# A change to a kernel

A Trainium2 kernel in raw Bass. Each change is traced through the code before it is run; then its result is given, and at the end why.

## The inputs

From the reference program:

~~~python
D_MODEL = 1024
BATCH = 1
SEQ = 256
DEPTH = 1
MIX_WIDTH = D_MODEL
SGU_GROUPS = 4
SGU_CH = D_MODEL // 8
SGU_WIDTH = SGU_GROUPS * SGU_CH
CHUNK = 128
DIFF_HEADS = 4
DIFF_QK_DIM = D_MODEL // 16
DIFF_V_DIM = 2 * DIFF_QK_DIM
DIFF_QK_WIDTH = DIFF_HEADS * 2 * DIFF_QK_DIM
DIFF_WIDTH = DIFF_HEADS * DIFF_V_DIM
Q_BLOCK = 128
IN_WIDTH = 2 * SGU_WIDTH + 2 * DIFF_QK_WIDTH + DIFF_WIDTH
MEM_LEN = 256
MEM_HEADS = 4
MEM_HEAD_DIM = D_MODEL // MEM_HEADS
MEM_WIDTH = MEM_HEADS * MEM_HEAD_DIM
N_GROUPS = 4
EXPERTS_PER_GROUP = 8
N_EXPERTS = N_GROUPS * EXPERTS_PER_GROUP
TOP_K = 2
D_EXPERT = D_MODEL // 2
EXPERT_BLOCK = 128
RMS_EPS = 1e-6
LN_EPS = 1e-5
N_MIXERS = 2
ATT_HEADS = 8
ATT_HEAD_DIM = D_MODEL // ATT_HEADS
MOBA_BLOCK = 256
MOBA_TOPK = 3
MOBA_QUERY_CHUNK = 32
MLSTM_HEADS = 8
MLSTM_DV = D_MODEL // MLSTM_HEADS
MLSTM_DQK = MLSTM_DV // 2
MLSTM_CHUNK = 64
GATE_SOFTCAP = 15.0
D_FF = 4 * D_MODEL
N_ATTN_LAYERS = (DEPTH + N_MIXERS - 1) // N_MIXERS
def setup_inputs(seed=0):
    out = dict(first_inputs(seed))
    for name, value in second_inputs(seed + 1).items():
        if name != "x":
            out[name + "_2"] = value
    return out
def setup_inputs(seed=0):
    import zlib
    import numpy as np
    out = dict(_drawn_inputs(seed))
    spreads = {}
    factors = {'sgu_ln_b': 3.914,
     'lambda_k1': 4.558,
     'lambda_q2': 4.616,
     'norm_xq': 2.844,
     'norm_mem': 3.618,
     'b_router_group': 50.016,
     'b_router_expert': 30.916,
     'norm_ffn': 3.055}
    for name, (base, spread) in spreads.items():
        noise = np.random.default_rng([zlib.crc32(name.encode()), seed]).standard_normal(out[name].shape)
        drawn = base * np.exp(spread * noise) if base else spread * noise
        out[name] = __import__('jax').numpy.asarray(drawn.astype(out[name].dtype))
    for name, factor in factors.items():
        out[name] = (out[name] * factor).astype(out[name].dtype)
    return out
~~~

## The kernel

This version passes the check below. Parts that the changes do not touch are left out, as marked.

~~~python
import math
import concourse.bass as bass
from concourse import mybir
F32 = mybir.dt.float32
I32 = mybir.dt.int32
F32R = mybir.dt.float32r
BF16 = mybir.dt.bfloat16
ALU = mybir.AluOpType
ACT = mybir.ActivationFunctionType
AX = mybir.AxisListType.X
P = 128
PIECE = 4096
UNIT = PIECE // 2
RING = 9
SLOTS = 64
TILE = 8192
# ... lines 17 to 19 left out
RMS_EPS = 1e-6
LN_EPS = 1e-5
class Count:
    def __init__(self, nc, name, order):
        self.sem = nc.alloc_semaphore(name)
        self.value = {}
        self.made = 0
        for key in order:
            self.value[key] = len(self.value) + 1
    def at(self, key):
        return self.sem, self.value[key]
    def inc(self, key):
        self.made += 1
        assert self.value[key] == self.made, key
        return self.sem, 1
# ... lines 35 to 38 left out
    def inc(self):
        self.made += 1
        return self.sem, 1
# ... lines 42 to 45 left out
        turn, kept, self.bank = list(range(8)), {}, {}
# ... lines 47 to 62 left out
    def freed(self, name):
        return self.free[self.bank[name]].at(name)
    def inc(self, name):
        return self.free[self.bank[name]].sem, 1
# ... lines 67 to 72 left out
    def inc(self, name):
        if name not in self.sems:
            self.sems[name] = self.nc.alloc_semaphore("load_" + name)
        return self.sems[name], 16
# ... lines 77 to 86 left out
    def at(self, name, experts):
        return self.sems[name], experts + self.AHEAD
    def inc(self, name):
        return self.sems[name], 1
# ... lines 91 to 102 left out
+vm0.0@6 +vm0.1@7 -vm0.0 -vm0.1 xqT00@2 xqT01@3 xqT10@0 xqT11@1 +vm1.0@4 +vm1.1@5 qm0@2 qm1@3
ms0@6 qm2@7 mt0@0 ms1@1 qm3@2 mo0@3 mt1@6 ms2@7 mo1@7 ms3@6 +om.0.0@0 +om.0.1@1 +om.1.0@2 +om.1.1@3 -vm1.0 -vm1.1
mt2@4 mt3@5 mo2@6 mo3@7 fT00@4 fT01@5 logT0@6 fT10@4 fT11@5 logits@6 logT1@7
-om.0.0 -om.0.1 -om.1.0 -om.1.1 +acc0@0 +acc1@1 +acc2@2 +acc3@3 ranks@5
"""
SECOND_BANKS = """
+z0@0 +z1@1 +z2@2 +z3@3 -z0 -z1 -z2 -z3
# ... lines 110 to 116 stand in the diff
    _, S, D = a["x"].shape
    NH = S // P
    KC = D // P
# ... lines 120 to 131 left out
    DFF = a["w_up_2"].shape[2]
    LAMBDA_INIT = 0.8 - 0.6 * math.exp(-0.3 * 0)
    assert (S, D, M, CHUNK, DE, KC, NH) == (256, 1024, 256, 128, 512, 8, 2)
    HALF = KC // 2
# ... lines 136 to 139 left out
    PE, DVE, SC, POOL, SP = nc.tensor, nc.vector, nc.scalar, nc.gpsimd, nc.sync
    at = -(-nc.sbuf_base // 32) * 32
    ring = nc.alloc_sbuf_tensor("ring", [P, RING * PIECE], F32)
    arena = [nc.alloc_sbuf_tensor(f"arena{i}", [P, 2048], F32) for i in range(7)]
# ... lines 144 to 149 stand in the diff
    ident = nc.alloc_sbuf_tensor("ident", [P, P], F32)
    ones = nc.alloc_sbuf_tensor("ones", [P, P], F32)
    alibi = nc.alloc_sbuf_tensor("alibi", [P, S], F32)
    iota = nc.alloc_sbuf_tensor("iota", [P, P], F32)
    gains = nc.alloc_sbuf_tensor("gains", [P, 6, KC], F32)
# ... lines 155 to 158 left out
    banks = [nc.alloc_psum_tensor(f"bank{i}", [P, 512], F32) for i in range(8)]
    def tok(t):
        return t[:, :].rearrange("p (h n) -> p h n", h=NH)
    def chunks(t):
        return t[:, :].rearrange("p (c t) -> p c t", t=S)
    X, XN, XT = tok(arena[0]), tok(arena[1]), chunks(arena[2])
# ... lines 165 to 173 left out
    lanes2, parts2 = pieces(3, 4, 5, 6), weight_parts("w2", slot_at(0))
# ... lines 175 to 194 left out
    NF = DFF // 256
# ... lines 196 to 208 left out
    def buffers(order, alone):
        of, before, held, turn = {}, {}, {}, 0
        for u in order:
            b = 2 if u in alone else turn % 2
            turn += u not in alone
            of[u], before[u], held[b] = b, alone.get(u, held.get(b)), u
        return of, before
    buffer1, buffer2 = buffers(order1, {"om3": "qm3"}), buffers(order2, {"o3": None})
# ... lines 217 to 224 left out
    row_high = Count(nc, "first_row_high", [f"{u}{c}" for u in ("v.0", "v.1") for c in range(3)])
    row_split = Count(nc, "first_row_split", [f"{u}{c}" for u in ("v.0", "v.1") for c in range(3)])
    early1 = Count(nc, "first_tokens0", [u for u in order1 if u[:2] in ("v.", "va", "ou", "vm", "om")])
# ... lines 228 to 233 stand in the diff
    squares = Count(nc, "squares", ("h0", "h1", "mem0", "mem1", "xq0", "xq1", "ffn0", "ffn1", "z0", "z1", "pre0", "pre1"))
    meansq = Count(nc, "mean_square", ("h0", "h1", "mem0", "mem1", "sgu", "o0", "o1", "xq0", "xq1", "ffn0", "ffn1",
# ... lines 236 to 246 stand in the diff
    heads = [f"d{u}" for u in range(8)] + [f"m{h}" for h in range(MH)] + [f"a{h}" for h in range(H2)]
    scored = Count(nc, "scored", heads)
    negmax = Count(nc, "negmax", heads)
# ... lines 250 to 273 left out
    G_MIX, G_XQ, G_MEM, G_FFN, G_PRE2, G_FFN2 = range(6)
# ... lines 275 to 288 left out
    xqT = [chunks(rounded("xqT_high", 2048, arena_at + 4 * TILE)), chunks(rounded("xqT_low", 2048, LOW1))]
# ... lines 290 to 308 left out
    def scratch(u):
        i = u % NSETS
        return arena[1][:, 512 * i:512 * (i + 1)]
# ... lines 312 to 314 left out
    def stat(tag, h):
        return small[:, {"h": 16, "mem": 88, "xq": 16, "ffn": 16, "pre": 20}[tag] + (1 if tag == "pre" else 2) * h:][:, 0:1]
# ... lines 317 to 336 left out
    def half_words(name, at_, n):
        return nc.alloc_sbuf_tensor_at(name, [P, n], BF16, offset=arena_at + 3 * TILE + 4 * at_)[:, :]
    tri16, ones16 = half_words("tri16", 1184, P), half_words("ones16", 1248, P)
    assigned = half_words("assigned", 1312, NH * NE).rearrange("p (h n) -> p h n", h=NH)
    def open_bank(plan, name):
        if before := plan.before(name):
            PE.wait_ge(*before)
        return banks[plan.bank[name]]
    def three(o, lhs, rhs, start, stop):
        (lh, ll), (rh, rl) = lhs, rhs
        PE.matmul(o, lh, rh, start=start, stop=False, skip_group_check=True)
        PE.matmul(o, lh, rl, start=False, stop=False, skip_group_check=True)
        return PE.matmul(o, ll, rh, start=False, stop=stop, skip_group_check=True)
    def features(u, plan, split, unit, parts, buffer, x, ready=()):
# ... lines 351 to 365 stand in the diff
        for h in halves:
            if ready:
                PE.wait_ge(*ready[h])
            for j, name in enumerate(into[h]):
                for c in range(n_rows):
                    f = first_row + c
                    if row_ready and h == halves[0]:
# ... lines 373 to 378 stand in the diff
        for h in halves:
            for r in ready[h]:
                PE.wait_ge(*r)
            for c4 in range(2):
                bank = open_bank(plan, f"{tag}{h}{c4}")
                for c in range(4):
                    last = PE.transpose(bank[:, c * P:(c + 1) * P], s[:, h, 4 * c4 + c, :], ident[:, :])
                last.then_inc(*turned.inc(f"{count_tag or tag}{h}{c4}"))
    def round_high(u, order, lanes, lane_sem, parts, buffer, high, unit):
        n = order.index(u)
        SC.wait_ge(lane_sem[n % len(lanes)], 16 * (n // len(lanes) + 1))
        if buffer[1][u]:
            SC.wait_ge(*unit.at(buffer[1][u]))
        SC.activation(parts[buffer[0][u]][0][:, :], lanes[n % len(lanes)], ACT.Copy).then_inc(*high.inc(u))
    def evacuate(plan, name, dst, scale=1.0, func=None):
        SC.activation(dst, banks[plan.bank[name]][:, :], func or ACT.Copy, scale=scale).then_inc(*plan.inc(name))
    def turned_highs(plan, tag, h, dst, gain, count_tag=None, groups=(0, 1)):
        for c4 in groups:
            name = f"{count_tag or tag}{h}{c4}"
            SC.wait_ge(*turned.at(name))
# ... lines 399 to 404 left out
    def square_sum(src, dump, name, s):
        SC.activation(dump, src, ACT.Square, scale=ROOT_D, accum_out=s).then_inc(*squares.inc(name))
    def scale_half(tag, h, dst, src):
        SC.wait_ge(*rstd.at(f"{tag}{h}"))
        SC.activation(dst[:, h, 512:1024], src[:, h, 512:1024], ACT.Copy, scale=stat(tag, h)).then_inc(*rows_s.inc(f"{tag}{h}"))
# ... lines 410 to 414 left out
    def turned_lows(plan, tag, h, dst, gain, count_tag=None, groups=(0, 1)):
        high, low = dst
        for c4 in groups:
            DVE.wait_ge(*t_high.at(f"{count_tag or tag}{h}{c4}"))
            for c in range(4):
                k = 4 * c4 + c
                o = slice(h * P, (h + 1) * P)
                last = DVE.scalar_tensor_tensor(
                    out=low[:, k, o], in0=banks[plan.bank[f"{tag}{h}{c4}"]][:, c * P:(c + 1) * P],
                    scalar=gains[:, gain, k:k + 1], in1=high[:, k, o].bitcast(F32), op0=ALU.mult, op1=ALU.subtract)
            last.then_inc(*plan.inc(f"{tag}{h}{c4}"))
    def mean_and_scale(tag, h, dst, src):
        name, r = f"{tag}{h}", stat(tag, h)
        DVE.wait_ge(*squares.at(name))
        DVE.tensor_scalar(r, r, RMS_EPS, None, ALU.add).then_inc(*meansq.inc(name))
        DVE.wait_ge(*rstd.at(name))
        DVE.tensor_scalar(dst[:, h, 0:512], src[:, h, 0:512], r, None, ALU.mult).then_inc(*rows_v.inc(name))
    def rsqrt(name, s):
        POOL.wait_ge(*meansq.at(name))
        POOL.tensor_tensor(s, s, minus_half[:, 0:s.shape[1]], ALU.pow).then_inc(*rstd.inc(name))
# ... lines 435 to 443 left out
    def first_sync():
        for h in range(NH):
            SP.dma_start(X[:, h, :], a["x"][0, h * P:(h + 1) * P, :]).then_inc(*loads.inc(f"x{h}"))
# ... lines 447 to 471 left out
        for n in range(2):
            w = (6 + 3 * n) % RING
            for i, src in enumerate((w_gate, w_up, w_down)):
# ... lines 475 to 478 left out
                else:
                    SP.wait_ge(*turned.at("memT11"))
                SP.dma_start(ring[:, (w + i) * PIECE:(w + i + 1) * PIECE], src[n]).then_inc(slot_sem[w + i], 16)
        SP.wait_ge(*unit1.at("om3"))
    def first_gpsimd():
        POOL.memset(ident[:, :], 0.0).then_inc(*consts.inc("zero"))
        POOL.memset(ones[:, :], 1.0).then_inc(*consts.inc("ones"))
        POOL.memset(minus_half, -0.5).then_inc(*consts.inc("half"))
        POOL.wait_ge(*consts.at("zero"))
        POOL.affine_select(out=ident[:, :], in_=ident[:, :], compare_op=ALU.not_equal, fill=1.0, base=0,
                           pattern=[[-1, P]], channel_multiplier=1).then_inc(*consts.inc("ident"))
# ... lines 490 to 492 left out
        POOL.affine_select(out=alibi[:, :], in_=alibi[:, :], compare_op=ALU.is_ge, fill=NEG, base=P,
                           pattern=[[-1, S]], channel_multiplier=1).then_inc(*consts.inc("alibi"))
# ... lines 495 to 501 left out
        for n in range(NH):
# ... lines 503 to 507 left out
            POOL.tensor_tensor(v[:, n, :], v[:, n, :], bc[:, 512:1024], ALU.add).then_inc(*vgain.inc(n))
# ... lines 509 to 524 left out
    def first_tensor():
        def f(u, x, ready=()):
            features(u, bank1, split1, unit1, parts1, buffer1, x, ready)
        def r(u, x, into, first_row, n_rows, closing, ready=None, halves=(0, 1)):
            rows(u, bank1, split1, unit1, early1, parts1, buffer1, x, into, first_row, n_rows, closing, ready, halves)
        def out_rows(tag, x, unit, ready=None, halves=(0, 1)):
            into = [[f"{tag}.{h}.{j}" for j in range(2)] for h in range(NH)]
# ... lines 532 to 539 left out
        def diff_scores(u):
            h, qb = divmod(u, NH)
            nk = (qb + 1) * P
# ... lines 543 to 579 left out
        def o_turn(qb):
# ... lines 581 to 584 left out
            last.then_inc(*turned.inc(f"oT{qb}"))
# ... lines 586 to 593 left out
        def logits_turned(h):
            PE.wait_ge(*bank1.freed(f"fT{h}0"))
            PE.wait_ge(*bank1.freed(f"fT{h}1"))
# ... lines 597 to 600 left out
            last.then_inc(*logits_mm.inc(f"turned{h}"))
        def logits_of(h):
            bank = open_bank(bank1, "logits") if h == 0 else banks[bank1.bank["logits"]]
            PE.wait_ge(*bank1.freed(f"logT{h}"))
            PE.transpose(bank[:, 64 * h:64 * h + NR], logT[:, h, :], ident[0:NR, 0:NR]).then_inc(*logits_mm.inc(f"logits{h}"))
# ... lines 606 to 614 left out
        def mem_apply(h):
            pT = scratch(h).rearrange("p (k q) -> p k q", q=S)
# ... lines 617 to 627 left out
        PE.wait_ge(*consts.at("ident"))
        turn(bank1, "hT", [(rows_v.at(f"h{h}"), rows_s.at(f"h{h}")) for h in range(NH)])
        open_pair("v")
        for half in range(2):
            u = f"v.{half}"
            rows(u, bank1, split1, unit1, early1, parts1, buffer1, hT, [["v.0"], ["v.1"]], 4 * half, 4, half == 1,
                 [bank1.freed(f"hT{h}{half}") for h in range(NH)],
                 row_ready=[row_split.at(f"{u}{c}") for c in range(3)] + [split1.at(u)])
# ... lines 636 to 640 left out
        bank = open_bank(bank1, "sguw")
        for g in range(GROUPS):
            last = PE.transpose(bank[:, g * P:(g + 1) * P], sgu_raw[:, g, :], ident[:, :])
        last.then_inc(*turned.inc("sguw"))
# ... lines 645 to 680 left out
        for unit in (2, 3):
            out_rows("out", mixedT, unit, [bank1.freed(f"oT{qb}") for qb in range(NH)])
        open_pair("vm0")
        for half in range(2):
            r(f"vm0.{half}", memT, [["vm0.0"], ["vm0.1"]], 4 * half, 4, half == 1)
# ... lines 686 to 694 stand in the diff
        f("qm2", xqT)
        mem_turn(0)
        mem_scores(1)
        f("qm3", xqT)
# ... lines 699 to 733 left out
        bank = open_bank(bank1, "ranks")
# ... lines 735 to 740 left out
    def first_scalar():
        def high(u):
            round_high(u, order1, lanes1, lane1_sem, parts1, buffer1, high1, unit1)
        def rows_high(u):
            n = order1.index(u)
            SC.wait_ge(lane1_sem[n], 16)
            for c in range(4):
                o = slice(512 * c, 512 * (c + 1))
                done = row_high.inc(f"{u}{c}") if c < 3 else high1.inc(u)
                SC.activation(parts1[buffer1[0][u]][0][:, o], lanes1[n][:, o], ACT.Copy).then_inc(*done)
# ... lines 751 to 753 left out
        def diff_exp(u):
            h, qb = divmod(u, NH)
            nk = (qb + 1) * P
# ... lines 757 to 763 left out
        def diff_turn_out(u):
            qb = u % NH
            SC.wait_ge(*probs_turned.at(f"d{u}"))
            SC.activation(scratch(u)[:, 256:256 + (qb + 1) * P], banks[bank1.bank[f"t{u}"]][:, 0:(qb + 1) * P],
                          ACT.Copy).then_inc(*bank1.inc(f"t{u}"))
        def o_copy(qb):
            SC.wait_ge(*applied.at(f"d{6 + qb}"))
            SC.activation(o_sb[qb].rearrange("p h n -> p (h n)"), banks[bank1.bank[f"O{qb}"]][:, :],
                          ACT.Copy).then_inc(*o_copied.inc(qb))
# ... lines 773 to 784 left out
        def mem_out(h):
            SC.wait_ge(*applied.at(f"m{h}"))
            SC.activation(flat(omT[0][:, 2 * h:2 * h + 2, :]), banks[bank1.bank[f"mo{h}"]][:, :],
                          ACT.Copy).then_inc(*head_high.inc(f"m{h}"))
        SC.dma_start(gains[:, G_MIX, :], a["norm_mix"]).then_inc(*loads.inc("gain_mix"))
        SC.wait_ge(*consts.at("ones"))
        SC.activation(small[:, 120:121], ones[:, 0:1], ACT.Square).then_inc(*own_s.inc())
# ... lines 792 to 825 left out
        SC.wait_ge(*turned.at("sguw"))
# ... lines 827 to 832 left out
        for n in range(NH):
            SC.wait_ge(*bank1.freed(f"g{n}"))
            SC.activation(mixedT[0][:, 0:4, n * P:(n + 1) * P], gated[n], ACT.Copy).then_inc(*sgu_high.inc(n))
# ... lines 836 to 860 left out
        for qb in range(NH):
            SC.wait_ge(*turned.at(f"oT{qb}"))
# ... lines 863 to 875 left out
        SC.wait_ge(*turned.at("oT1"))
# ... lines 877 to 889 left out
        SC.wait_ge(*turned.at("xqT11"))
# ... lines 891 to 913 left out
        SC.dma_start(wr, a["w_router"].rearrange("p (c n) -> p c n", c=KC)).then_inc(*loads.inc("router"))
# ... lines 915 to 918 left out
        def token_chunks(h):
            SC.wait_ge(*turned.at(f"fT{h}1"))
# ... lines 921 to 924 left out
            last.then_inc(*bank1.inc(f"fT{h}1"))
# ... lines 926 to 929 left out
        def token_rows(h):
            SC.wait_ge(*rstd.at(f"ffn{h}"))
            SC.activation(rows_high_low[0][:, h, :], X[:, h, :], ACT.Copy,
                          scale=stat("ffn", h)).then_inc(*rows_s.inc(f"ffn{h}"))
# ... lines 934 to 940 left out
        SC.activation(ones16, ones[:, :], ACT.Copy).then_inc(*rank_parts.inc("ones"))
# ... lines 942 to 946 left out
    def first_vector():
# ... lines 948 to 956 left out
        def diff_soft_a(u):
            h, qb = divmod(u, NH)
            nk = (qb + 1) * P
# ... lines 960 to 975 left out
        def diff_soft_b(u):
            nk = (u % NH + 1) * P
# ... lines 978 to 1178 left out
    def choose_experts():
        def wide(ap, n):
# ... lines 1181 to 1228 left out
        DVE.scalar_tensor_tensor(out=el2, in0=hot1, scalar=-3.0e38, in1=el, op0=ALU.mult, op1=ALU.add).then_inc(*own_v.inc())
# ... lines 1230 to 1247 left out
        DVE.scalar_tensor_tensor(out=place, in0=ranks[:, 0:2 * NE].rearrange("p (h n) -> p h n", h=NH), scalar=1.0,
                                 in1=assigned, op0=ALU.add, op1=ALU.mult).then_inc(*own_v.inc())
        DVE.wait_ge(*own_v.last())
    def weigh_choice():
        def wide(ap, n):
# ... lines 1253 to 1298 left out
    def gather(q, trio, p, buffer, bank, width=TRIO * SLOTS):
# ... lines 1300 to 1383 left out
    def build_onehots(q, e, width, buffer, places, pieces_read):
        DVE.wait_ge(*q.at("piece", pieces_read))
        wide = [P, NH, width, SLOTS]
# ... lines 1387 to 1390 left out
    def build_route(q, e, b, turned_):
        DVE.wait_ge(*q.at("turned", turned_))
# ... lines 1393 to 1400 left out
    def build_lone_route(q, e, turned_):
        DVE.wait_ge(*q.at("turned", turned_))
# ... lines 1403 to 1408 left out
    def xT_odd_out(q, trio, p, buffer, bank, gate_up_read, width=TRIO * SLOTS):
        DVE.wait_ge(*q.at("piece", NPIECES * trio + p + 1))
        DVE.wait_ge(*q.at("gate_up", gate_up_read))
        wide = [P, 2, width]
# ... lines 1413 to 1416 left out
    def routeT_out(q, turn_, b, o, scattered):
        DVE.wait_ge(*q.at("turned", turn_ + 1))
        DVE.wait_ge(*q.at("scattered", scattered))
        DVE.tensor_reduce(SLOT_WEIGHT[:, b, o:o + 1], MISC[:, 0:NH * P], AX, ALU.add).then_inc(*q.inc("slot_weight"))
# ... lines 1421 to 1488 left out
    def tensor_begin():
        for h in range(NH):
            PE.wait_ge(*rows_s.at(f"ffn{h}"))
# ... lines 1492 to 1547 left out
    round_high("v0.0", order2, lanes2, lane2_sem, parts2, buffer2, high2, unit2)
    y_high_out(q, NE - 1, LAST % 3, 1, NE, LAST)
    round_high("v0.1", order2, lanes2, lane2_sem, parts2, buffer2, high2, unit2)
# ... lines 1551 to 1555 left out
    def load_second(u):
        n = order2.index(u)
        if n >= len(lanes2):
            SP.wait_ge(*split2.at(order2[n - len(lanes2)]))
# ... lines 1560 to 1616 left out
    with nc.If(spill > 0):
        for engine in engines:
            engine.wait_ge(*q.at("scattered", NE // 2))
        for m in range(passes):
# ... lines 1621 to 1625 left out
            DVE.tensor_scalar(SP_IOTA, iota[:, :], float(SLOTS * (m + 1)), None, ALU.add).then_inc(spill_iota_sem, 1)
# ... lines 1627 to 1633 left out
        for engine in engines:
            engine.wait_ge(*sq.at("scattered", passes * NE))
    bank2 = Banks(nc, SECOND_BANKS, "second_")
# ... lines 1637 to 1646 stand in the diff
    stored = nc.alloc_semaphore("stored")
    def second_sync():
        load_second(order2[8])
        SP.wait_ge(*rows_v.at("p1"))
# ... lines 1651 to 1653 left out
        SP.wait_ge(*added.at("a11"))
# ... lines 1655 to 1657 left out
        for h in range(NH):
            for j in range(2):
                o = slice(512 * j, 512 * (j + 1))
                SP.wait_ge(*added.at(f"y{h}{j}"))
                SP.dma_start(out[0, h * P:(h + 1) * P, o], X[:, h, o]).then_inc(stored, 16)
        SP.wait_ge(stored, 16 * NH * 2)
    def second_gpsimd():
        for h in range(NH):
            rsqrt(f"p{h}", small[:, 20 + h:21 + h])
            r1 = small[:, 16 + 2 * h:17 + 2 * h]
            POOL.tensor_tensor(r1, r1, minus_half[:, 0:1], ALU.pow).then_inc(*rstd.inc(f"z{h}"))
        rsqrt("a0", small[:, 16:17])
        rsqrt("a1", small[:, 18:19])
        rsqrt("pre0", stat("pre", 0))
        rsqrt("pre1", stat("pre", 1))
        rsqrt("y0", small[:, 16:17])
        rsqrt("y1", small[:, 18:19])
# ... lines 1675 to 1689 stand in the diff
                PE.wait_ge(*bank2.freed(f"k{h // 2}"))
            bank = open_bank(bank2, f"s{h}")
            for qb in range(NH):
                nk = (qb + 1) * P
                last = PE.matmul(bank[:, qb * S:qb * S + nk], q2T[:, h, qb * P:(qb + 1) * P], k2T[:, h, 0:nk],
                                 start=True, stop=True)
            last.then_inc(*scored.inc(f"a{h}"))
        def own_turn(h):
            sc = scratch(h)
            PE.wait_ge(*softened.at(f"a{h}"))
            bank = open_bank(bank2, f"t{h}")
            PE.transpose(bank[:, 0:P], sc[:, 0:P], ident[:, :])
            PE.transpose(bank[:, P:2 * P], sc[:, S:S + P], ident[:, :])
            PE.transpose(bank[:, 2 * P:3 * P], sc[:, S + P:S + 2 * P], ident[:, :]).then_inc(*probs_turned.inc(f"a{h}"))
        def own_apply(h):
            pT = scratch(h)
# ... lines 1706 to 1709 left out
            bank = open_bank(bank2, f"a{h}")
            hd = slice(h * DH2, (h + 1) * DH2)
            PE.matmul(bank[:, 0:S], v2[:, 0, hd], pT[:, 0:S], start=True, stop=False)
            PE.matmul(bank[:, P:S], v2[:, 1, hd], pT[:, S:S + P], start=False, stop=True).then_inc(*applied.inc(f"a{h}"))
# ... lines 1714 to 1719 stand in the diff
            r(f"v0.{half}", xT2, [["v0.0"], ["v0.1"]], 4 * half, 4, half == 1,
              [bank2.freed(f"pT{h}{half}") for h in range(NH)])
        f("q0", xT2)
        f("k0", xT2)
        f("q1", xT2)
        own_scores(0)
        own_scores(1)
        f("k1", xT2)
        f("q2", xT2)
# ... lines 1729 to 1763 left out
        PE.wait_ge(*bank2.freed("a6"))
        PE.wait_ge(*bank2.freed("a7"))
# ... lines 1766 to 1776 stand in the diff
    def second_scalar():
        def high(u):
            round_high(u, order2, lanes2, lane2_sem, parts2, buffer2, high2, unit2)
        def part_square(tag, h, j, name):
            SC.activation(tok(arena[2])[:, h, 512 * j:512 * (j + 1)], banks[bank2.bank[name]][:, :], ACT.Square,
                          scale=ROOT_D, accum_out=small[:, 16 + 2 * h + j:17 + 2 * h + j]).then_inc(*part_sq.inc(f"{tag}{h}{j}"))
        def part_squares(tag, h, names):
            for j in range(2):
                part_square(tag, h, j, names[j])
        def z_squares(h):
            SC.wait_ge(*bank2.freed(f"z{2 * h}"))
            SC.wait_ge(*bank2.freed(f"z{2 * h + 1}"))
            square_sum(X[:, h, :], XN[:, h, :], f"z{h}", small[:, 20 + h:21 + h])
        QSCALE = float(DH2) ** -0.5
        def feature_out(u, dst, scale=1.0):
            SC.wait_ge(*unit2.at(u))
            evacuate(bank2, u, dst, scale)
        def own_exp(h):
            sc = scratch(h).rearrange("p (q k) -> p q k", q=NH)
            st = stats(h)
            SC.wait_ge(*negmax.at(f"a{h}"))
            for qb in range(NH):
                nk = (qb + 1) * P
                last = SC.activation(sc[:, qb, 0:nk], sc[:, qb, 0:nk], ACT.Exp, bias=st[:, 2 + qb:3 + qb],
                                     accum_out=st[:, 4 + qb:5 + qb])
            last.then_inc(*exped.inc(f"a{h}"))
        def own_turn_out(h):
            SC.wait_ge(*probs_turned.at(f"a{h}"))
            SC.activation(scratch(h)[:, 0:3 * P], banks[bank2.bank[f"t{h}"]][:, 0:3 * P], ACT.Copy).then_inc(*bank2.inc(f"t{h}"))
# ... lines 1806 to 1817 stand in the diff
        z_squares(0)
        part_square("z", 1, 1, "z3")
        z_squares(1)
        turned_highs(bank2, "pT", 0, xT2[0], G_PRE2)
        turned_highs(bank2, "pT", 1, xT2[0], G_PRE2)
        for h in range(NH):
            SC.wait_ge(*rstd.at(f"z{h}"))
            SC.wait_ge(*rows_v.at(f"p{h}"))
            SC.activation(X[:, h, :], X[:, h, :], ACT.Copy, scale=small[:, 16 + 2 * h:17 + 2 * h]).then_inc(*rows_s.inc(f"x{h}"))
# ... lines 1827 to 1867 left out
        own_out(4)
        own_out(5)
        high("o3")
# ... lines 1871 to 1890 stand in the diff
            else:
# ... lines 1892 to 1901 stand in the diff
        def gained(tag, into, h, names):
            s = small[:, 16 + 2 * h:18 + 2 * h]
# ... lines 1904 to 1912 stand in the diff
            DVE.tensor_tensor(X[:, b // 2, o], banks[b][:, :], bc[:, o], ALU.mult).then_inc(*bank2.inc(f"z{b}"))
        def z_mean(h):
            s1, s2 = small[:, 16 + 2 * h:18 + 2 * h], small[:, 20 + h:21 + h]
            DVE.tensor_scalar(s1[:, 0:1], s1[:, 0:1], s1[:, 1:2], RMS_EPS, ALU.add, ALU.add).then_inc(*own_v.inc())
            DVE.wait_ge(*own_v.last())
            DVE.wait_ge(*squares.at(f"z{h}"))
            DVE.scalar_tensor_tensor(out=s2, in0=s1[:, 0:1], scalar=RMS_EPS, in1=s2, op0=ALU.mult,
                                     op1=ALU.add).then_inc(*meansq.inc(f"p{h}"))
        def z_rows(h):
            DVE.wait_ge(*rstd.at(f"p{h}"))
            DVE.tensor_scalar(XN[:, h, :], X[:, h, :], small[:, 20 + h:21 + h], None,
                              ALU.mult).then_inc(*rows_v.inc(f"p{h}"))
        def own_soft_a(h):
# ... lines 1926 to 1931 left out
            for qb in range(NH):
                nk = (qb + 1) * P
# ... lines 1934 to 1942 left out
        def own_soft_b(h):
            sc = scratch(h).rearrange("p (q k) -> p q k", q=NH)
# ... lines 1945 to 1948 left out
            for qb in range(NH):
                nk = (qb + 1) * P
                last = DVE.tensor_scalar(sc[:, qb, 0:nk], sc[:, qb, 0:nk], st[:, 6 + qb:7 + qb], None, ALU.mult)
            last.then_inc(*softened.inc(f"a{h}"))
        def own_low(h):
            DVE.wait_ge(*head_high.at(f"a{h}"))
            DVE.tensor_tensor(o_parts[1][:, h, :], banks[bank2.bank[f"a{h}"]][:, 0:S], o_parts[0][:, h, :].bitcast(F32),
                              ALU.subtract).then_inc(*bank2.inc(f"a{h}"))
        def add_post(tag, h):
            DVE.wait_ge(*rstd.at(f"{tag}{h}"))
            for j in range(2):
                o = slice(512 * j, 512 * (j + 1))
                DVE.scalar_tensor_tensor(out=X[:, h, o], in0=XN[:, h, o], scalar=small[:, 16 + 2 * h:17 + 2 * h],
                                         in1=X[:, h, o], op0=ALU.mult, op1=ALU.add).then_inc(*added.inc(f"{tag}{h}{j}"))
        def value_out(j, h):
# ... lines 1964 to 1973 stand in the diff
            DVE.tensor_tensor(hidden_parts[1][:, o], scratch(2 * (i % 2) + 1), hidden_parts[0][:, o].bitcast(F32),
                              ALU.subtract).then_inc(*sq_low.inc(i))
# ... lines 1976 to 1985 left out
        turned_lows(bank2, "pT", 0, xT2, G_PRE2)
# ... lines 1987 to 2027 left out
        low("o3")
        own_low(6)
        own_low(7)
        low("f0")
        DVE.wait_ge(*loads.after("mix_post", 1))
        DVE.wait_ge(*applied.at("a7"))
        DVE.wait_ge(*rows_s.at("x1"))
        gained("a", XN, 0, ["o.0.0", "o.0.1"])
# ... lines 2036 to 2049 stand in the diff
            else:
                low(f"y{i + 3 - NF}")
        for i in range(3, NF):
            low(f"y{i}")
        DVE.wait_ge(*loads.after("ffn_post", 1))
        for h in range(NH):
            gained("y", XN, h, [f"y.{h}.0", f"y.{h}.1"])
            add_post("y", h)
    second_sync()
    second_gpsimd()
    second_tensor()
    second_scalar()
    second_vector()
INPUTS = ("x", "mem", "w_in", "sgu_ln_g", "sgu_ln_b", "sgu_w", "sgu_b", "lambda_q1", "lambda_k1", "lambda_q2",
# ... lines 2064 to 2088 left out
~~~

## The check

Each version is built for the chip and then run in the instruction-level simulator with its race detector on. The run must end, and the outputs must be finite and agree with the reference within bounds. A version can fail by a data race, a semaphore race, a deadlock, NaN or inf, wrong values, a read of memory that it has not written, or a refusal by the build. The simulator fills memory that was never written with NaN and refuses most reads of bytes that still belong to an earlier tile.

## Change 1, to the kernel above

~~~diff
--- before.py
+++ after.py
@@ -110,7 +110,7 @@
 pT00@4 pT01@5 pT10@6 pT11@7 +v0.0 +v0.1 -v0.0 -v0.1 q0 k0 q1 s0 s1 k1 q2 t0 t1 s2 s3 k2 a0 a1
 q3 t2 t3 s4 s5 k3 a2 a3 +v1.0@4 +v1.1@5 t4 t5 s6 s7 +o.0.0@0 +o.0.1@1 +o.1.0@2 +o.1.1@3 -v1.0 -v1.1
 a4@6 a5@7 t6@4 t7@5 a6@6 a7@7 -o.0.0 -o.0.1 -o.1.0 -o.1.1
-fT00@4 fT01@5 fT10@6 fT11@7 f0 f1 f2 f3 f4 f5 f6 f7 f8 f9 f10 f11 f12 f13 f14 f15
+fT00@4 fT01@5 fT10@6 fT11@7 f0 f1 r2 f2 f3 f4 f5 f6 f7 f8 f9 f10 f11 f12 f13 f14 f15
 +y.0.0@0 +y.0.1@1 +y.1.0@2 +y.1.1@3
 """
 def build_program(nc, a, out):
@@ -144,6 +144,8 @@
     arena_at = at + RING * PIECE * 4
     def rounded(name, n, offset):
         return nc.alloc_sbuf_tensor_at(name, [P, n], F32R, offset=offset)
+    def arena_piece(name, offset):
+        return nc.alloc_sbuf_tensor_at(name, [P, 256], F32, offset=offset)[:, :]
     def slot_at(s):
         return at + s * PIECE * 4
     bc = nc.alloc_sbuf_tensor("gain_rows", [P, 1024], F32)
@@ -228,6 +230,7 @@
     high2 = Count(nc, "second_high", order2)
     split2 = Count(nc, "second_split", order2)
     unit2 = Count(nc, "second_multiplied", order2)
+    closed2 = Count(nc, "second_first_bank", [f"{t}.{h}.0" for t in "oy" for h in range(2)])
     early2 = Count(nc, "second_tokens0", [u for u in order2 if u[0] in "voy"])
     bank1 = Banks(nc, FIRST_BANKS, "first_")
     consts = Count(nc, "constants", ("zero", "ones", "half", "ident", "dist", "alibi", "iota", "tri1", "tri", "rank"))
@@ -236,11 +239,12 @@
                                        "p0", "p1", "a0", "a1", "pre0", "pre1", "y0", "y1"))
     rstd = Count(nc, "rstd", ("h0", "h1", "mem0", "mem1", "sgu", "o0", "o1", "xq0", "xq1", "ffn0", "ffn1", "p0", "z0", "p1",
                               "z1", "a0", "a1", "pre0", "pre1", "y0", "y1"))
-    rows_v = Count(nc, "scaled_rows_v", ("h0", "h1", "mem0", "mem1", "xq0", "xq1", "p0", "p1", "pre0", "pre1"))
-    rows_s = Count(nc, "scaled_rows_s", ("h0", "h1", "mem0", "mem1", "xq0", "xq1", "ffn0", "ffn1", "x0", "x1", "pre0", "pre1"))
+    rows_v = Count(nc, "scaled_rows_v", ("h0", "h1", "mem0", "mem1", "xq0", "xq1", "p0", "p1"))
+    rows_s = Count(nc, "scaled_rows_s", ("h0", "h1", "mem0", "mem1", "xq0", "xq1", "ffn0", "ffn1", "x0", "x1"))
     turned = Count(nc, "turned", [f"{t}{h}{c}" for t in ("hT", "memT") for h in range(2) for c in range(2)]
                    + ["sguw", "oT0", "oT1"]
-                   + [f"{t}{h}{c}" for t in ("xqT", "fT", "pT", "eT") for h in range(2) for c in range(2)])
+                   + [f"{t}{h}{c}" for t in ("xqT", "fT", "pT", "eT") for h in range(2) for c in range(2)] + ["r2"])
+    norm_wide = Count(nc, "norm_wide", ("f0", "f1"))
     t_high = Count(nc, "turned_high", [f"hT{h}{c}" for c in range(2) for h in range(2)]
                    + [f"{t}{h}{c}" for t in ("memT", "xqT", "pT", "eT") for h in range(2)
                                        for c in range(2)])
@@ -351,15 +355,18 @@
         PE.wait_ge(*split.at(u))
         w = [t[:, :].rearrange("p (c n) -> p c n", c=KC) for t in parts[buffer[0][u]]]
         bank = open_bank(plan, u)
-        for n in range(2):
-            for k in range(KC):
-                if n == 0 and ready and k % HALF == 0:
-                    PE.wait_ge(*plan.freed(ready[k // HALF]))
-                last = three(bank[:, n * S:(n + 1) * S], [t[:, k, n * P:(n + 1) * P] for t in w],
-                             [t[:, k, :] for t in x], k == 0, k == KC - 1)
+        order = [(n, k) for n in range(2) for k in range(KC)]
+        if ready:
+            order.sort(key=lambda nk: nk[1] // HALF)
+        for n, k in order:
+            if ready and n == 0 and k % HALF == 0:
+                for name in ready[k // HALF]:
+                    PE.wait_ge(*plan.freed(name))
+            last = three(bank[:, n * S:(n + 1) * S], [t[:, k, n * P:(n + 1) * P] for t in w],
+                         [t[:, k, :] for t in x], k == 0, k == KC - 1)
         last.then_inc(*unit.inc(u))
     def rows(u, plan, split, unit, early, parts, buffer, x, into, first_row, n_rows, closing, ready=None,
-             halves=(0, 1), row_ready=None):
+             halves=(0, 1), row_ready=None, closed=None):
         if not row_ready:
             PE.wait_ge(*split.at(u))
         w = [t[:, :].rearrange("p (c n) -> p c n", c=n_rows) for t in parts[buffer[0][u]]]
@@ -373,6 +380,8 @@
                         PE.wait_ge(*row_ready[c])
                     last = three(banks[plan.bank[name]][:, :], [t[:, f, h * P:(h + 1) * P] for t in x],
                                  [t[:, c, 512 * j:512 * (j + 1)] for t in w], f == 0, closing and c == n_rows - 1)
+                if closed and closing and j == 0:
+                    last.then_inc(*closed.inc(name))
             last.then_inc(*(early.inc(u) if h == 0 else unit.inc(u)))
     def turn(plan, tag, ready, count_tag=None, src=XN, halves=(0, 1)):
         s = src.rearrange("t h (c p) -> t h c p", p=P)
@@ -686,9 +695,7 @@
         turn(bank1, "xqT", [(rows_v.at(f"xq{h}"), rows_s.at(f"xq{h}")) for h in range(NH)])
         open_pair("vm1")
         r("vm1.0", memT, [["vm1.0"], ["vm1.1"]], 0, 4, False)
-        PE.wait_ge(*bank1.freed("xqT00"))
-        PE.wait_ge(*bank1.freed("xqT01"))
-        f("qm0", xqT, ("xqT10", "xqT11"))
+        f("qm0", xqT, (("xqT00", "xqT10"), ("xqT01", "xqT11")))
         f("qm1", xqT)
         PE.wait_ge(*bank1.freed("km3"))
         mem_scores(0)
@@ -1637,10 +1644,11 @@
     xT2 = [chunks(rounded("xT_high", 2048, arena_at + 2 * TILE)), chunks(rounded("xT_low", 2048, slot_at(2)))]
     o_parts = [chunks(rounded("o_high", 2048, arena_at + 6 * TILE)), chunks(rounded("o_low", 2048, slot_at(2) + TILE))]
     hidden_parts = [rounded("hidden_high", 8192, arena_at + 3 * TILE), rounded("hidden_low", 8192, slot_at(7))]
+    wide2, row2 = [arena_piece(f"norm_{name}2", slot_at(2) + TILE + 1024 * i) for i, name in enumerate(("wide", "row"))]
     hid = [t[:, :].rearrange("p (f t) -> p f t", t=S) for t in hidden_parts]
     q2T, k2T, v2 = chunks(arena[3]), chunks(arena[4]), tok(arena[5])
     part_sq = Count(nc, "part_squares", [f"{t}{h}{j}" for t in ("z", "a", "y") for h in range(NH) for j in range(2)])
-    relu_done = Count(nc, "relu", range(NF))
+    norm_row = Count(nc, "norm_row", ("f",))
     sq_high = Count(nc, "squared_high", range(NF))
     sq_low = Count(nc, "squared_low", range(NF))
     added = Count(nc, "added", [f"{t}{h}{j}" for t in ("a", "y") for h in range(NH) for j in range(2)])
@@ -1675,15 +1683,16 @@
     def second_tensor():
         def f(u, x, ready=()):
             features(u, bank2, split2, unit2, parts2, buffer2, x, ready)
-        def r(u, x, into, first_row, n_rows, closing, ready=None, halves=(0, 1)):
-            rows(u, bank2, split2, unit2, early2, parts2, buffer2, x, into, first_row, n_rows, closing, ready, halves)
+        def r(u, x, into, first_row, n_rows, closing, ready=None, halves=(0, 1), closed=None):
+            rows(u, bank2, split2, unit2, early2, parts2, buffer2, x, into, first_row, n_rows, closing, ready, halves,
+                 closed=closed)
         def out_rows(tag, x, unit, of, halves=(0, 1)):
             into = [[f"{tag}.{h}.{j}" for j in range(2)] for h in range(NH)]
             if unit == 0:
                 for h in halves:
                     for j in range(2):
                         open_bank(bank2, f"{tag}.{h}.{j}")
-            r(f"{tag}{unit}", x, into, 2 * unit, 2, unit == of - 1, halves=halves)
+            r(f"{tag}{unit}", x, into, 2 * unit, 2, unit == of - 1, halves=halves, closed=closed2)
         def own_scores(h):
             if h % 2 == 0:
                 PE.wait_ge(*bank2.freed(f"q{h // 2}"))
@@ -1714,6 +1723,20 @@
         def open_pair(tag):
             for h in range(NH):
                 open_bank(bank2, f"{tag}.{h}")
+        def turn_sum(h):
+            for c4 in range(2):
+                PE.wait_ge(*added.at(f"a{h}{c4}"))
+                bank = open_bank(bank2, f"fT{h}{c4}")
+                for c in range(4):
+                    o = (4 * c4 + c) * P
+                    last = PE.transpose(bank[:, c * P:(c + 1) * P], X[:, h, o:o + P], ident[:, :])
+                last.then_inc(*turned.inc(f"eT{h}{c4}"))
+        def turn_norms():
+            bank = open_bank(bank2, "r2")
+            for h in range(NH):
+                PE.wait_ge(*norm_wide.at(f"f{h}"))
+                last = PE.transpose(bank[:, h * P:(h + 1) * P], wide2[:, h * P:(h + 1) * P], ident[:, :])
+            last.then_inc(*turned.inc("r2"))
         turn(bank2, "pT", [(rows_v.at(f"p{h}"),) for h in range(NH)])
         open_pair("v0")
         for half in range(2):
@@ -1766,11 +1789,12 @@
         out_rows("o", o_parts, 3, 4, (0,))
         out_rows("o", o_parts, 2, 4, (1,))
         out_rows("o", o_parts, 3, 4, (1,))
-        turn(bank2, "fT", [(rows_v.at(f"pre{h}"), rows_s.at(f"pre{h}")) for h in range(NH)], "eT")
-        PE.wait_ge(*bank2.freed("fT00"))
-        PE.wait_ge(*bank2.freed("fT01"))
+        for h in range(NH):
+            turn_sum(h)
         for i in range(NF):
-            f(f"f{i}", xT2, ("fT10", "fT11") if i == 0 else ())
+            f(f"f{i}", xT2, (("fT00", "fT10"), ("fT01", "fT11")) if i == 0 else ())
+            if i == 1:
+                turn_norms()
         for i in range(NF):
             PE.wait_ge(*sq_low.at(i))
             out_rows("y", hid, i, NF)
@@ -1806,12 +1830,13 @@
         def own_out(h):
             SC.wait_ge(*applied.at(f"a{h}"))
             SC.activation(o_parts[0][:, h, :], banks[bank2.bank[f"a{h}"]][:, 0:S], ACT.Copy).then_inc(*head_high.inc(f"a{h}"))
-        def relu(i):
-            SC.wait_ge(*unit2.at(f"f{i}"))
-            SC.activation(scratch(2 * (i % 2)), banks[bank2.bank[f"f{i}"]][:, :], ACT.Relu).then_inc(*relu_done.inc(i))
         def squared_high(i):
+            kept, square = scratch(2 * (i % 2)), scratch(2 * (i % 2) + 1)
             SC.wait_ge(*bank2.freed(f"f{i}"))
-            SC.activation(hidden_parts[0][:, 512 * i:512 * (i + 1)], scratch(2 * (i % 2) + 1), ACT.Copy).then_inc(*sq_high.inc(i))
+            if i >= 2:
+                SC.wait_ge(*sq_low.at(i - 2))
+            SC.activation(square, kept, ACT.Square)
+            SC.activation(hidden_parts[0][:, 512 * i:512 * (i + 1)], kept, ACT.Square).then_inc(*sq_high.inc(i))
         SC.wait_ge(*q.at("scattered", NE // 2))
         part_squares("z", 0, ["z0", "z1"])
         part_square("z", 1, 0, "z2")
@@ -1871,20 +1896,22 @@
         own_out(6)
         own_out(7)
         high("f0")
-        SC.wait_ge(*early2.at("o3"))
-        part_squares("a", 0, ["o.0.0", "o.0.1"])
-        SC.wait_ge(*unit2.at("o3"))
-        part_squares("a", 1, ["o.1.0", "o.1.1"])
-        for h in range(NH):
-            SC.wait_ge(*added.at(f"a{h}1"))
-            square_sum(X[:, h, :], XN[:, h, :], f"pre{h}", stat("pre", h))
-            scale_half("pre", h, XN, X)
+        for h, whole in ((0, early2), (1, unit2)):
+            SC.wait_ge(*closed2.at(f"o.{h}.0"))
+            part_square("a", h, 0, f"o.{h}.0")
+            SC.wait_ge(*whole.at("o3"))
+            part_square("a", h, 1, f"o.{h}.1")
         turned_highs(bank2, "fT", 0, xT2[0], G_FFN2, "eT")
         turned_highs(bank2, "fT", 1, xT2[0], G_FFN2, "eT")
         high("f1")
+        for h in range(NH):
+            SC.wait_ge(*added.at(f"a{h}1"))
+            square_sum(X[:, h, :], XN[:, h, :], f"pre{h}", stat("pre", h))
         high("f2")
+        SC.wait_ge(*turned.at("r2"))
+        SC.activation(row2, banks[bank2.bank["r2"]][:, 0:S], ACT.Copy).then_inc(*norm_row.inc("f"))
+        SC.wait_ge(*norm_row.at("f"))
         for i in range(NF):
-            relu(i)
             squared_high(i)
             if i + 3 < NF:
                 high(f"f{i + 3}")
@@ -1892,10 +1919,11 @@
                 high(f"y{i + 3 - NF}")
         for i in range(3, NF):
             high(f"y{i}")
-        SC.wait_ge(*early2.at(f"y{NF - 1}"))
-        part_squares("y", 0, ["y.0.0", "y.0.1"])
-        SC.wait_ge(*unit2.at(f"y{NF - 1}"))
-        part_squares("y", 1, ["y.1.0", "y.1.1"])
+        for h, whole in ((0, early2), (1, unit2)):
+            SC.wait_ge(*closed2.at(f"y.{h}.0"))
+            part_square("y", h, 0, f"y.{h}.0")
+            SC.wait_ge(*whole.at(f"y{NF - 1}"))
+            part_square("y", h, 1, f"y.{h}.1")
     def second_vector():
         def low(u):
             take_low(u, order2, lanes2, parts2, buffer2, high2, split2)
@@ -1904,9 +1932,11 @@
             for j in range(2):
                 o = slice(512 * j, 512 * (j + 1))
                 DVE.wait_ge(*part_sq.at(f"{tag}{h}{j}"))
+                if j == 1:
+                    DVE.tensor_scalar(s[:, 0:1], s[:, 0:1], s[:, 1:2], RMS_EPS, ALU.add,
+                                      ALU.add).then_inc(*meansq.inc(f"{tag}{h}"))
                 DVE.tensor_tensor(into[:, h, o], banks[bank2.bank[names[j]]][:, :], bc[:, o],
                                   ALU.mult).then_inc(*bank2.inc(names[j]))
-            DVE.tensor_scalar(s[:, 0:1], s[:, 0:1], s[:, 1:2], RMS_EPS, ALU.add, ALU.add).then_inc(*meansq.inc(f"{tag}{h}"))
         def z_gained(b):
             o = slice(512 * (b % 2), 512 * (b % 2 + 1))
             DVE.wait_ge(*part_sq.at(f"z{b // 2}{b % 2}"))
@@ -1964,10 +1994,15 @@
             DVE.wait_ge(*(early2 if h == 0 else unit2).at(f"v{j}.1"))
             DVE.tensor_scalar(v2[:, h, 512 * j:512 * (j + 1)], banks[bank2.bank[f"v{j}.{h}"]][:, :], 1.0, None,
                               ALU.mult).then_inc(*bank2.inc(f"v{j}.{h}"))
-        def squared(i):
-            DVE.wait_ge(*relu_done.at(i))
-            DVE.tensor_tensor(scratch(2 * (i % 2) + 1), banks[bank2.bank[f"f{i}"]][:, :], scratch(2 * (i % 2)),
-                              ALU.mult).then_inc(*bank2.inc(f"f{i}"))
+        def norm_kept(i):
+            if i >= 2:
+                DVE.wait_ge(*sq_high.at(i - 2))
+            DVE.wait_ge(*unit2.at(f"f{i}"))
+            DVE.scalar_tensor_tensor(
+                out=scratch(2 * (i % 2)).rearrange("p (n t) -> p n t", t=S),
+                in0=banks[bank2.bank[f"f{i}"]][:, :].rearrange("p (n t) -> p n t", t=S), scalar=0.0,
+                in1=row2.rearrange("p (n t) -> p n t", n=1).to_broadcast([P, 2, S]), op0=ALU.max,
+                op1=ALU.mult).then_inc(*bank2.inc(f"f{i}"))
         def squared_low(i):
             DVE.wait_ge(*sq_high.at(i))
             o = slice(512 * i, 512 * (i + 1))
@@ -2036,14 +2071,22 @@
         add_post("a", 0)
         gained("a", XN, 1, ["o.1.0", "o.1.1"])
         add_post("a", 1)
-        mean_and_scale("pre", 0, XN, X)
-        mean_and_scale("pre", 1, XN, X)
-        turned_lows(bank2, "fT", 0, xT2, G_FFN2, "eT")
-        turned_lows(bank2, "fT", 1, xT2, G_FFN2, "eT")
+        for c4 in range(2):
+            for h in range(NH):
+                turned_lows(bank2, "fT", h, xT2, G_FFN2, "eT", groups=(c4,))
         low("f1")
+        for h in range(NH):
+            r = stat("pre", h)
+            DVE.wait_ge(*squares.at(f"pre{h}"))
+            DVE.tensor_scalar(r, r, RMS_EPS, None, ALU.add).then_inc(*meansq.inc(f"pre{h}"))
+        for h in range(NH):
+            DVE.wait_ge(*rstd.at(f"pre{h}"))
+            DVE.tensor_scalar(wide2[:, h * P:(h + 1) * P], ones[:, :], stat("pre", h), None,
+                              ALU.mult).then_inc(*norm_wide.inc(f"f{h}"))
         low("f2")
+        DVE.wait_ge(*norm_row.at("f"))
         for i in range(NF):
-            squared(i)
+            norm_kept(i)
             squared_low(i)
             if i + 3 < NF:
                 low(f"f{i + 3}")
~~~

### Trace

**Step 1, the hunks in order.**
- `SECOND_BANKS`: a new name `r2` stands between `f1` and `f2`.
- `arena_piece`: a [128, 256] F32 view at a byte offset.
- `closed2`: new count over `o.0.0, o.1.0, y.0.0, y.1.0`.
- `rows_v` and `rows_s` lose `pre0/pre1`; `turned` gains `r2`; `norm_wide` is new.
- `features`: `ready` becomes name tuples, and the (n, k) order is sorted by k half.
- `rows`: optional increment of `closed` at j = 0.
- `qm0`: two waits move into `ready`.
- `wide2`, `row2` at `slot_at(2) + TILE` and 1024 bytes on; `relu_done` replaced by `norm_row`.
- Second part PE: `closed2` passed on; `turn_sum` and `turn_norms` added; `f0` takes four ready names.
- Second part ACT: relu gone, two Squares, the r2 copy, earlier part squares.
- Second part DVE: the mean moves earlier in `gained`; `norm_kept`, wide writes, reordered lows.

**Step 2, `r2` in the bank plan.** Who frees its bank? The only accesses are `bank = open_bank(bank2, "r2")` on PE, two transposes counted by `turned.inc("r2")`, and on ACT `SC.activation(row2, banks[bank2.bank["r2"]][:, 0:S], ACT.Copy).then_inc(*norm_row.inc("f"))`. That increment goes to `norm_row`, not to `bank2.inc("r2")`. The name is new, so no unchanged line left out can free it by name.

The allocator's body is partly left out. What is printed is `return self.free[self.bank[name]].at(name)` for a wait, and `return self.free[self.bank[name]].sem, 1` for an increment. So each bank has one semaphore, and `Count.at` gives a name's ordinal in that bank's order. If r2 is ordinal n on its bank, n increments are needed to pass its release, and only n - 1 are ever made before its successor.

**Step 3, is there a successor?** After `fT00@4 ... fT11@7` come f0, f1, r2, f2 to f15: 17 unpinned names on the `turn = list(range(8))` rotation. Counting on from r2, f2 to f8 are seven names, so under an eight-bank rotation f9 is the eighth and lands on r2's bank. If fewer banks rotate, it lands sooner. `open_bank` does `if before := plan.before(name): PE.wait_ge(*before)`, so PE waits there for r2's ordinal n.

First trips: f0, f1 and r2 open on releases of older users. In a middle trip, f2 to f8 use other banks and run. At f9 the semaphore stands at n - 1. The next increment on that bank would be `bank2.inc("f9")` in `norm_kept(9)`, which first does `DVE.wait_ge(*unit2.at("f9"))`, made by PE after the blocked wait. PE waits for DVE and DVE for PE. ACT then stops in `high("f11")` on `unit2.at("f9")`. No printed increment breaks this cycle.

Does passing code leave a bank's first reader uncounted? `own_out` counts `head_high`, but `own_low` then does `bank2.inc(f"a{h}")` on the same bank, so a release still happens. r2 has no second reader.

**Step 4, the sorted order in `features`.** For `qm0`, sorting by `nk[1] // HALF` with HALF = 4 gives (0,0..3), (1,0..3), (0,4..7), (1,4..7). Both n share one bank: columns 0 to 255 and 256 to 511. `three(..., k == 0, ...)` sets start at (0,0) and at (1,0). Does the second start disturb the first group? The Trainium skill's PSUM page says that a first matmul clears the written bits of the whole 2 KiB bank on the quadrants it writes, and that two groups open at once there cannot both use it. So (1,0) clears the bits of columns 0 to 255. Then (0,4), with start False, overwrites those columns, and the sum over k = 0..3 of n = 0 is lost. The following matmuls add again.

The result is finite and wrong for half of qm0, and again for f0. This is a second fault. It sets no semaphore, so it stops nothing; it would show only in the comparison after the run.

**Step 5, do the waits in that order cover the reads?** At (0,0) PE waits `xqT00` and `xqT10`; at (0,4) `xqT01` and `xqT11`. Group (1,0..3) reads only the first half. All x reads are covered.

**Step 6, `closed2`.** For j = 0, c = n_rows - 1 with closing true, `last` is the closing matmul into `o.h.0`. The j = 1 matmul then carries `early` or `unit`, so no instruction gets two increments. PE order is o h0, o h1, y h0, y h1, which matches the count's order. ACT then reads bank j = 0 while PE writes bank j = 1; these are different banks.

**Step 7, bytes of `wide2` and `row2`.** They lie on the first 2048 bytes of `o_low`. PE last reads `o_low` in `o3`. The wide write follows `rstd` pre, `squares` pre, `added a11`, and `part_sq a11`, which waits `unit2.at("o3")`. The overlay is closed by that chain. `wide2` is written for both h before `PE.wait_ge(*norm_wide.at(f"f{h}"))`; `row2` is read only after `DVE.wait_ge(*norm_row.at("f"))`.

**Step 8, `norm_kept` and `squared_high`.** Two scratch pairs alternate. At i = 2, DVE waits `sq_high.at(0)` before rewriting `kept`, and ACT waits `sq_low.at(0)` before rewriting `square`. The first Square has no increment; the second has one. ACT's queue is strict FIFO by the PSUM page, and `own_exp` likewise counts only its last activation. Operands: one PSUM input and one SBUF input on VectorE, which is allowed. The algebra max(z, 0) · r, squared, equals relu(r·z)², since r is positive.

**Step 9, removed waits and XN.** Turning X waits on `added.at(f"a{h}{c4}")`, one for each half of 512 columns. The Square dump into XN waits on `added a{h}1`, after `add_post` has read XN. The scratch sets in arena[1] are first written after the norm row, hence after both dumps. The early mean in `gained` at j = 1 waits on part square j = 1, and the sum for j = 0 precedes it.

**Step 10, weighing.** Two faults stand: the unreleased r2 bank and the interleaved groups in one bank. The wrong sums arise earlier in time, but appear only once outputs are compared. The missing release blocks PE at about f9 on every schedule, so the run should never reach that comparison. The forecast is a deadlock. Should the left-out allocator somehow not require r2's release, wrong values would be expected instead.

Verdict before the run: it deadlocks (chance of passing: 4 in 100).

### Result

The version failed with a data race.

~~~text
RaceCondition: Single-core race (core 0)
READ(arena1) without proper synchronization with prior op WRITE(arena1) which is DVE instruction #657, but this READ is only synchronized with DVE instructions through #656.
Prior Instruction I-7185 : DVE TensorTensor out=[dt.float32@arena1_set+512:[[2048, 128], [1, 512]]] in=[dt.float32@bank1_set:[[512, 128], [1, 512]], dt.float32@gain_rows_set+512:[[1024, 128], [1, 512]]] op=AluOpType.mult  update:S[second_bank1_free]++1
Current Instruction I-7188 : DVE TensorScalarPtr out=[dt.float32@arena0_set+512:[[2048, 128], [1, 512]]] in=[dt.float32@arena1_set+512:[[2048, 128], [1, 512]], dt.float32@small_set+16:[[128, 128], [1, 1]], dt.float32@arena0_set+512:[[2048, 128], [1, 512]]] op0=AluOpType.mult reverse0=False op1=AluOpType.add reverse1=False apply_transpose=False is_tensor_scalar_addr=False is_scalar_tensor_tensor=True is_tensor_tensor_scan=False negate_second_output=False  update:S[added]++1
~~~

## Trying a fix

The message: in `add_post`, DVE I-7188 reads columns 512 to 1023 of arena1, written by #657, I-7185, but is ordered only through #656. `gained` formerly issued the mean after both products, so `rstd` covered them. The change puts the mean (#656) before the j = 1 product (#657), leaving the product uncovered. A wait on that product's own bank release orders it and keeps the early mean; `add_post` serves `a` and `y`. Same slip: the early `turned_highs` writes arena2 over the `a` square dumps, so ACT waits `part_sq` first. Steps 2 and 4 also hold: the r2 copy must release its bank, whose `freed` then replaces `norm_row`, and in the sorted order only matmul (0, 0) may start the bank in `features`.

~~~diff
--- before.py
+++ after.py
@@ -364,5 +364,5 @@
                     PE.wait_ge(*plan.freed(name))
             last = three(bank[:, n * S:(n + 1) * S], [t[:, k, n * P:(n + 1) * P] for t in w],
-                         [t[:, k, :] for t in x], k == 0, k == KC - 1)
+                         [t[:, k, :] for t in x], n == 0 and k == 0, k == KC - 1)
         last.then_inc(*unit.inc(u))
     def rows(u, plan, split, unit, early, parts, buffer, x, into, first_row, n_rows, closing, ready=None,
@@ -1649,5 +1649,4 @@
     q2T, k2T, v2 = chunks(arena[3]), chunks(arena[4]), tok(arena[5])
     part_sq = Count(nc, "part_squares", [f"{t}{h}{j}" for t in ("z", "a", "y") for h in range(NH) for j in range(2)])
-    norm_row = Count(nc, "norm_row", ("f",))
     sq_high = Count(nc, "squared_high", range(NF))
     sq_low = Count(nc, "squared_low", range(NF))
@@ -1902,4 +1901,5 @@
             SC.wait_ge(*whole.at("o3"))
             part_square("a", h, 1, f"o.{h}.1")
+        SC.wait_ge(*part_sq.at("a11"))
         turned_highs(bank2, "fT", 0, xT2[0], G_FFN2, "eT")
         turned_highs(bank2, "fT", 1, xT2[0], G_FFN2, "eT")
@@ -1910,6 +1910,6 @@
         high("f2")
         SC.wait_ge(*turned.at("r2"))
-        SC.activation(row2, banks[bank2.bank["r2"]][:, 0:S], ACT.Copy).then_inc(*norm_row.inc("f"))
-        SC.wait_ge(*norm_row.at("f"))
+        SC.activation(row2, banks[bank2.bank["r2"]][:, 0:S], ACT.Copy).then_inc(*bank2.inc("r2"))
+        SC.wait_ge(*bank2.freed("r2"))
         for i in range(NF):
             squared_high(i)
@@ -1938,4 +1938,5 @@
                 DVE.tensor_tensor(into[:, h, o], banks[bank2.bank[names[j]]][:, :], bc[:, o],
                                   ALU.mult).then_inc(*bank2.inc(names[j]))
+            DVE.wait_ge(*bank2.freed(names[1]))
         def z_gained(b):
             o = slice(512 * (b % 2), 512 * (b % 2 + 1))
@@ -2085,5 +2086,5 @@
                               ALU.mult).then_inc(*norm_wide.inc(f"f{h}"))
         low("f2")
-        DVE.wait_ge(*norm_row.at("f"))
+        DVE.wait_ge(*bank2.freed("r2"))
         for i in range(NF):
             norm_kept(i)
~~~

The DVE wait counts the j = 1 product itself, so `add_post` reads finished rows. The r2 release supplies the increment before f9, and one start per bank leaves the second group's bits clear, so its first matmul overwrites. The risks are that the left-out `Banks` code gives no ordinal to the last `y` names, that it treats r2 differently, or that another uncovered access was hidden by the early stop. A pass is likely. Chance of passing: 75 in 100.

The patched version passed the check.

The run confirms that the patched version passes the whole check; it was not run on a chip. The wait in `gained` cures the race and keeps the early mean. It also holds the j = 0 add until the j = 1 product is done; a wait in `add_post` before the j = 1 add would spare that. The `part_sq`, start-flag and r2 hunks were not tested alone, and the r2 hunk rests on the partly left-out allocator.

## Why change 1 failed

A read on the same engine needs a completion wait or an explicit drain that reaches the write: the message finds this READ synchronized only through #656, and the Trainium skill's VectorE page agrees that issue order does not make such a read safe. Before the change, the mean behind both products carried the increment on which `rstd` rested.

On a chip the harm is not settled (not run): the j = 0 add stands between the pair, and the page measured that one intervening DVE op removed the staleness, without promising it.

The trace in hindsight. Step 9 went wrong. It says "The early mean in `gained` at j = 1 waits on part square j = 1" and tests only the mean's inputs. It did not ask what the mean's increment had ordered for later readers. Listing the DVE order in `gained` and `add_post` would have shown the j = 1 product behind the increment.

Step 9 also looked only at the Square dumps into XN and missed those of `part_square` into arena2. The change puts the `fT` `turned_highs` ahead of the `added` waits that had ordered its writes behind those dumps. For h = 0 it writes chunks 4 to 7, which lie on the h = 1 dumps, while its `turned` waits reach only `added.at("a01")`, and so only the part squares of h = 0. The patch's wait on `part_sq.at("a11")` covers them. The message does not report this pair.

Step 10 ranked only the deadlock and the wrong sums. The unordered read in `add_post("a", 0)` comes before `f0`, so it is met before PE could block at about f9. The first run shows neither the missing r2 release nor the cleared group bits: it stopped before PE could reach f9 and before the outputs were compared. Both follow from the PSUM page and the code as far as it is printed. The patched version mends both along with the race, so its pass agrees with steps 2 and 4 but does not show what either fault alone would have done.

To carry over. When an instruction that carries a semaphore increment is moved ahead of another on the same compute engine's queue, list each later access, on any engine, that relied on that increment to cover the instruction it now precedes. When an access is moved ahead of a wait, list what that wait had ordered before it.
